# A change to a kernel

A Trainium2 kernel in Tile for eight cores. Each change is traced through the code before it is run; then its result is given, and at the end why.

## The inputs

From the reference program:

~~~python
D_MODEL = 2048
BATCH = 1
SEQ = 128
DEPTH = 1
DEC_BATCH = 1
DEC_SEQ = 128
PAST_LEN = 128
GRID_W = 64
NA_HEADS = 8
HEAD_DIM = 128
NA_WIDTH = NA_HEADS * HEAD_DIM
FOURIER_GROUPS = 4
FOURIER_GROUP_DIM = 256
FOURIER_WIDTH = FOURIER_GROUPS * FOURIER_GROUP_DIM
WIN_ROWS_MAX = 8
WIN_COLS = 16
N_GROUPS = 4
EXPERTS_PER_GROUP = 4
N_EXPERTS = N_GROUPS * EXPERTS_PER_GROUP
TOP_K_FINE = 2
EXPERT_HIDDEN = 512
N_MOD = 6
IN_WIDTH = FOURIER_WIDTH + 3 * NA_WIDTH + 2 * D_MODEL
Q_BLOCK = 128
EPS = 1e-6
NEG_INF = -1e30
kernel_name = "hybrid_fnet_natten_hmoe_diffusion_step"
_drawn_inputs = setup_float32
def setup_float32(seed: int = 0) -> dict:
    key = jax.random.key(0)
    ks = jax.random.split(key, 24)
    f32 = jnp.float32
    def nrm(k, shape, scale):
        return jax.random.normal(k, shape, f32) * scale
    cache_shape = (DEC_BATCH, DEPTH, PAST_LEN, NA_HEADS, HEAD_DIM)
    return {
        "x_prompt": nrm(ks[0], (BATCH, SEQ, D_MODEL), 1.0),
        "x_sample": nrm(ks[1], (DEC_BATCH, DEC_SEQ, D_MODEL), 1.0),
        "cache_k_ctx": nrm(ks[2], cache_shape, 1.0),
        "cache_v_ctx": nrm(ks[3], cache_shape, 1.0),
        "c": nrm(ks[4], (DEC_BATCH, D_MODEL), 1.0),
        "c_ctx": nrm(ks[5], (D_MODEL,), 1.0),
        "norm1_g": 1.0 + nrm(ks[6], (DEPTH, D_MODEL), 0.02),
        "norm2_g": 1.0 + nrm(ks[7], (DEPTH, D_MODEL), 0.02),
        "w_ada": nrm(ks[8], (DEPTH, D_MODEL, N_MOD * D_MODEL), 0.5 * D_MODEL ** -0.5),
        "b_ada": nrm(ks[9], (DEPTH, N_MOD * D_MODEL), 0.01),
        "w_in": nrm(ks[10], (DEPTH, D_MODEL, IN_WIDTH), D_MODEL ** -0.5),
        "b_in": nrm(ks[11], (DEPTH, IN_WIDTH), 0.01),
        "w_fourier": nrm(ks[12], (DEPTH, FOURIER_WIDTH, D_MODEL), FOURIER_WIDTH ** -0.5),
        "w_na_o": nrm(ks[13], (DEPTH, NA_WIDTH, D_MODEL), NA_WIDTH ** -0.5),
        "rpb": nrm(ks[14], (DEPTH, NA_HEADS, 2 * WIN_ROWS_MAX - 1, 2 * WIN_COLS - 1), 0.02),
        "w_out": nrm(ks[15], (DEPTH, D_MODEL, D_MODEL), D_MODEL ** -0.5),
        "w_router_group": nrm(ks[16], (DEPTH, D_MODEL, N_GROUPS), D_MODEL ** -0.5),
        "b_router_group": nrm(ks[17], (DEPTH, N_GROUPS), 0.01),
        "w_router_expert": nrm(ks[18], (DEPTH, D_MODEL, N_EXPERTS), D_MODEL ** -0.5),
        "b_router_expert": nrm(ks[19], (DEPTH, N_EXPERTS), 0.01),
        "w_exp_gate": nrm(ks[20], (DEPTH, N_EXPERTS, D_MODEL, EXPERT_HIDDEN), D_MODEL ** -0.5),
        "w_exp_up": nrm(ks[21], (DEPTH, N_EXPERTS, D_MODEL, EXPERT_HIDDEN), D_MODEL ** -0.5),
        "w_exp_down": nrm(ks[22], (DEPTH, N_EXPERTS, EXPERT_HIDDEN, D_MODEL), EXPERT_HIDDEN ** -0.5),
        "final_norm_g": 1.0 + nrm(ks[23], (D_MODEL,), 0.02),
    }
def setup_float32(seed=0):
    import zlib
    import numpy as np
    out = dict(_drawn_inputs(seed))
    spreads = {}
    factors = {'cache_k_ctx': 2.994,
     'norm1_g': 2.919,
     'norm2_g': 6.919,
     'b_ada': 4.295,
     'b_in': 6.191,
     'rpb': 8.0,
     'b_router_group': 8.0,
     'b_router_expert': 8.0,
     'final_norm_g': 2.877}
    for name, (base, spread) in spreads.items():
        noise = np.random.default_rng([zlib.crc32(name.encode()), seed]).standard_normal(out[name].shape)
        drawn = base * np.exp(spread * noise) if base else spread * noise
        out[name] = __import__('jax').numpy.asarray(drawn.astype(out[name].dtype))
    for name, factor in factors.items():
        out[name] = (out[name] * factor).astype(out[name].dtype)
    return out
def setup_inputs():
    return {k: jnp.asarray(v).astype(jnp.bfloat16) for k, v in setup_float32(0).items()}
~~~

## The kernel

This version passes the check below. Parts that the changes do not touch are left out, as marked.

~~~python
import numpy as np
import ml_dtypes
import concourse.bass as bass
from concourse.libnrt import TRN2_NUM_CORES_PER_NODE, PhysicalAddress, logical_to_physical_core_id
from concourse.replica_groups import get_dma_mask_from_physical
from concourse import mybir
BF = mybir.dt.bfloat16
F32 = mybir.dt.float32
F16 = mybir.dt.float16
I32 = mybir.dt.int32
AF = mybir.ActivationFunctionType
OP = mybir.AluOpType
AX = mybir.AxisListType
RG = [list(range(8))]
ALL = ("core_a", "core_b", "hbm")
D = 2048
CAP = 64
STEP = 64
EPS = 1e-6
DEPTH = 4
def input_shard_spec():
    return {
# ... lines 23 to 46 left out
    iota = np.broadcast_to(np.where(slot < STEP, slot - 256, 512)[None, :], (128, CAP))
# ... lines 48 to 54 left out
    pick = np.zeros((128, 40))
# ... lines 56 to 60 left out
        lo = (r % 2) * 128
# ... lines 62 to 65 left out
        np.concatenate(dft, axis=1).astype(np.float16),
    )
def kernel(tc, ins, outs):
    nc = tc.nc
    V, S, G, T = nc.vector, nc.scalar, nc.gpsimd, nc.tensor
# ... lines 71 to 80 left out
    ):
        def acc(shape, dt=F32):
            return pacc.tile(shape, dt, name="acc", tag="acc")
        def trp(shape, dt=BF):
            return ptr.tile(shape, dt, name="tr", tag="tr")
        def st(shape, dt, name):
            return sb.tile(shape, dt, name=name)
        def big(name, tag, dt=BF, n=4096):
            return sb.tile([128, n], dt, name=name, tag=tag, bufs=1)
        def t2(name):
            return sb.tile([128, 2, 256], F32, name=name, tag="t2", bufs=7)
        junk_ps = pjk.tile([128, 512], F32, name="junk_ps")
        def warm_pe(n, mov):
            for _ in range(n):
                T.matmul(out=junk_ps[:], lhsT=ident, rhs=mov, start=True, stop=True)
        wd_hist = []
        def wload(out, in_, cut=2):
            n = out.shape[1]
            for lo, hi in ((0, n * (cut - 1) // cut), (n * (cut - 1) // cut, n)):
                d = nc.sync.dma_start(out=out[:, lo:hi], in_=in_[:, lo:hi])
                if len(wd_hist) >= DEPTH:
                    tc.add_manual_dep(
                        d.ins, wd_hist[-DEPTH].ins.name,
                        mybir.DependencyInfo(mybir.DependencyClass.Sync, mybir.DependencyReason.DATA),
                        reason="throttle",
                    )
                wd_hist.append(d)
        def w8():
            return wp.tile([128, 4096], BF, name="w8", tag="w8", bufs=12)
        def bcast(c, k, dst, src):
            return c.remote_dma_broadcast_einops(dst, src, remote_sem=c.sems[k], repeat="R p f -> S p R f")
        def link(arm, src, dst):
            src, dst = (logical_to_physical_core_id(arm.logical - arm.logical % 8 + r) for r in (src, dst))
            return get_dma_mask_from_physical(src, dst), PhysicalAddress.from_phys(dst)
        def engines(arm, src, dst):
            return bin(link(arm, src, dst)[0]).count("1")
        def p2p(c, arm, peer, sem, out, in_):
            mask, to = link(arm, arm.logical % 8, peer)
            c.remote_dma(out, in_, remote_sem=sem, pid=to.pnc, routing_id=to.rid, dma_engine_mask=mask)
            return bin(mask).count("1")
        def to_rank0(c, arm, sem, slot, mine):
            rank = arm.logical % 8
            if rank:
                p2p(c, arm, 0, sem, slot(rank), mine)
            return 0 if rank else sum(engines(arm, r, 0) for r in range(1, 8))
        mod1 = st([128, 8, 2, 2, 2], F32, "mod1")
        bufA = st([128, 8, 512], BF, "bufA")
        rAll = st([128, 8, 47], F32, "rAll")
        fAll = bufA[:, :, 0:256].bitcast(F16)
        naAll = sb.tile([128, 8, 256], F16, name="naAll", tag="na", bufs=1)
        mAll = big("mAll", "eM", F16).rearrange("p (r f) -> p r f", r=8)
        pairIn = st([128, 5, 256], F16, "pairIn")
        C1 = tc.collective(replica_groups=RG, shared_outs=[mod1[:], naAll[:], mAll, fAll, rAll[:], pairIn[:]], sems=10)
        cc = C1.__enter__()
        cst = st([128, 684 + CAP], BF, "cst")
        c_in = st([128, 2, 16], BF, "c_in")
# ... lines 137 to 141 left out
        wload(x_sb[:, 1, :], ins["x_sample"][0])
        ident, tri, ones, flip = (cst[:, i * 128:(i + 1) * 128] for i in range(4))
        iota = cst[:, 512:512 + CAP]
        ebm = cst[:, 512 + CAP:640 + CAP].rearrange("p (b m) -> p b m", b=2)
        i4c = cst[:, 640 + CAP:644 + CAP]
        pick = cst[0:64, 644 + CAP:684 + CAP]
        b_in, b_ada = ins["b_in"], ins["b_ada"]
# ... lines 149 to 155 left out
        pad = st([128, 2, 2, 8], F32, "pad")
        mx = st([128, 2, 2, 8], F32, "mx")
        mi = st([128, 2, 2, 8], mybir.dt.uint32, "mi")
        V.memset(pad[:], -3.0e38)
        G.dma_start(out=rows[0:96, 0, :], in_=b_ada[0].rearrange("(r c) -> r c", c=128))
        G.tensor_tensor(out=warm[:], in0=warm[:], in1=mhalf[:], op=OP.pow)
# ... lines 162 to 164 left out
        def load_ada(s):
            t = w8().rearrange("p (j n) -> p j n", j=16)
            src = ins["w_ada"][0, :, 2048 * s:2048 * (s + 1)][:, bass.ds(pid * 256, 256)].rearrange("(p j) n -> p j n", p=128)
            for h in range(2):
                wload(t[:, h * 8:(h + 1) * 8], src[:, h * 8:(h + 1) * 8])
            wada[s] = t
# ... lines 171 to 175 left out
        brr = st([128, 20], BF, "brr")
        gfb = st([128, 256], BF, "gfb")
        wr = st([128, 2, 20], BF, "wr")
# ... lines 179 to 181 left out
        G.dma_start(out=rows[64:80, 1, :], in_=ins["norm1_g"][0].rearrange("(h c) -> h c", h=16))
        G.dma_start(out=rows[0:64, 1, :], in_=b_in[0].rearrange("(r c) -> r c", c=128))
        G.dma_start(out=rows[80:96, 1, :], in_=ins["norm2_g"][0].rearrange("(h c) -> h c", h=16))
        G.dma_start(out=cdf[:, 0:256], in_=dftc[:, 0:256])
        G.dma_start(out=cdf[:, 256:768], in_=dftc[:, 256:][:, bass.ds(pid * 512, 512)])
        G.dma_start(out=bvrow[:], in_=b_in[0:1, 3072:4096][:, bass.ds(two * 256, 256)])
        G.dma_start(out=kc_n[:], in_=ins["cache_k_ctx"][0, 0, :, 0, :])
# ... lines 189 to 205 left out
            src = w_in[0, bass.ds(par * 1024, 1024), 1024 * i:1024 * (i + 1)][:, bass.ds(two * 256, 256)].rearrange("(j p) n -> p j n", p=128)
            wload(t, src)
            wi[nm] = t
        nc.sync.dma_start(out=wr[:, :, 0:4], in_=ins["w_router_group"][0].rearrange("(h p) n -> p h n", h=2))
        nc.sync.dma_start(out=wr[:, :, 4:20], in_=ins["w_router_expert"][0].rearrange("(h p) n -> p h n", h=2))
        for i, nm in ((0, "ga"), (1, "gb")):
            t = w8().rearrange("p (j n) -> p j n", j=16)
            for h in range(2):
# ... lines 214 to 219 left out
        wload(wF, ins["w_fourier"][0].rearrange("(j p) n -> p j n", p=128))
        wN = fn[:, 2048:4096].rearrange("p (j n) -> p j n", j=8)
        wload(wN, ins["w_na_o"][0].rearrange("(j p) n -> p j n", p=128))
        nc.sync.dma_start(out=brr[:, 0:4], in_=ins["b_router_group"][0:1, :].broadcast_to([128, 4]))
        nc.sync.dma_start(out=brr[:, 4:20], in_=ins["b_router_expert"][0:1, :].broadcast_to([128, 16]))
        nc.sync.dma_start(out=gfb[:], in_=ins["final_norm_g"][:].unsqueeze(0).broadcast_to([128, 256]))
        for s in (3, 4, 2, 5):
            load_ada(s)
        wO = w8().rearrange("p (j n) -> p j n", j=16)
        src = ins["w_out"][0].rearrange("(j p) n -> p j n", p=128)
        for h in range(2):
            wload(wO[:, h * 8:(h + 1) * 8], src[:, h * 8:(h + 1) * 8])
        wg, wu = {}, {}
        def load_gu(name, dst, e):
            halves = []
            for h in range(2):
                t = w8().rearrange("p (j n) -> p j n", j=8)
                src = ins[name][0, e, 1024 * h:1024 * (h + 1), :].rearrange("(j p) n -> p j n", p=128)
                for i in range(2):
                    wload(t[:, i * 4:(i + 1) * 4], src[:, i * 4:(i + 1) * 4])
                halves.append(t)
            dst[e] = halves
# ... lines 242 to 248 left out
                cols = bass.ds((two + q) % 4 * 512, 512) if e else slice(q * 512, (q + 1) * 512)
                wload(t[:, q % 2], ins["w_exp_down"][0, e, :, cols].rearrange("(k p) n -> p k n", p=128), cut=4 if (e, q) == (1, 3) else 2)
                wdn[e, q] = t[:, q % 2]
        sh2r = st([128, 16, 128], F16, "sh2r")
        ind = st([128, 128], BF, "ind")
        mh = st([128, 16, 64], F16, "mh")
        cs = st([128, 2, 16], F16, "cs")
        S.activation(cs[:], c_in[:], AF.Silu)
        hT = big("hT", "eC", F16)
# ... lines 258 to 261 left out
        ident16 = st([128, 128], F16, "ident16")
        ident32 = st([128, 128], F32, "ident32")
# ... lines 264 to 286 left out
        modT = st([128, 6, 2, 2], F32, "modT")
        mod01 = st([128, 2, 2, 2], F32, "mod01")
        def ada(s, out):
            ps = trp([128, 2, 2], F32)
            for h in range(2):
                for j in range(16):
                    T.matmul(out=ps[:, h, :], lhsT=wada[s][:, j, h * 128:(h + 1) * 128], rhs=cs[:, :, j], start=(j == 0), stop=(j == 15))
            V.tensor_tensor(out=out, in0=ps[:], in1=rT[:, 8 + 2 * s:10 + 2 * s].unsqueeze(2).broadcast_to([128, 2, 2]), op=OP.add)
        ada(1, mod01[:, 1])
        ada(0, mod01[:, 0])
        inc = bcast(cc, 0, mod1[:].rearrange("p r s h b -> p r (s h b)"), mod01[:].rearrange("p s h b -> p (s h b)"))
        cc.wait_inc(cc.sems[0], inc, acquire=[mod1[:]])
        G.memset(mh[:], 0.0)
        G.memset(sh2r[:], 0.0)
        G.memset(ind[:], 0.0)
        xc = st([128, 2, 256], BF, "xc")
        V.tensor_copy(xc[:], x_sb[:, :, bass.ds(pid * 256, 256)])
        S.activation(warm[:], mhalf[:], AF.Exp)
# ... lines 305 to 315 left out
        V.tensor_scalar(out=hb[:], in0=rT[:, 4:8], scalar1=0.5, scalar2=None, op0=OP.mult)
# ... lines 317 to 334 left out
        def proj(nm, col):
            ps = acc([128, 256])
            for j in range(16):
                T.matmul(out=ps[:], lhsT=wi[nm][:, j, col * 128:(col + 1) * 128], rhs=hT[:, j, :], start=(j == 0), stop=(j == 15))
            return ps
        def evac(ps, out, bias, func=AF.Identity, scale=1.0):
            S.activation(out, ps[:], func, bias=bias, scale=scale)
        parts = sb.tile([128, 2048], F16, name="parts", tag="teT", bufs=1)
# ... lines 343 to 352 left out
        ps = acc([128, 2, 256])
# ... lines 354 to 364 left out
        for i, (lo, hi) in enumerate(((0, 2), (2, 4), (4, 5))):
            cc.wait_inc(cc.sems[7 + i], incs[i], acquire=[pairIn[:, lo:hi]])
        th = sb.tile([128, 2, 2, 256], F32, name="th", tag="ye", bufs=1)
        def gate(gi, h):
            evac(proj(("ga", "gb")[gi], h), th[:, gi, h, :], hb[:, 2 * gi + h:2 * gi + h + 1], AF.Tanh, 0.5)
# ... lines 370 to 377 left out
        Xf = sb.tile([128, 2, 256], F16, name="Xf", tag="Pw", bufs=1)
# ... lines 379 to 393 left out
        ps = trp([128, 128])
# ... lines 395 to 399 left out
        T.matmul(out=fl_ps[:], lhsT=flip, rhs=rpbw[:], start=True, stop=True)
# ... lines 401 to 406 left out
        cc.wait_inc(cc.sems[1], inc, acquire=[fAll])
        SC = 128 ** -0.5
# ... lines 409 to 434 left out
        V.tensor_tensor(out=v16[:], in0=own, in1=got, op=OP.add)
# ... lines 436 to 455 left out
        cc.wait_inc(cc.sems[2], inc, acquire=[naAll[:]])
        ps = trp([128, 128], F16)
        T.transpose(ps[:], kT[:, 0:128], ident16[:])
        S.activation(kv[:, 0, :], ps[:], AF.Copy)
        V.tensor_tensor(out=kv[:, 1:2, :], in0=own[:, 0:1], in1=got[:, 0:1], op=OP.add)
# ... lines 461 to 468 left out
        V.scalar_tensor_tensor(out=m1[:], in0=th[:, 0], scalar=1.0, in1=psA[:], op0=OP.add, op1=OP.mult)
        xcT = st([128, 2, 256], BF, "xcT")
        ps = trp([128, 2, 2, 128])
# ... lines 472 to 477 left out
        mT = st([128, 2, 256], F16, "mT")
# ... lines 479 to 484 left out
        yAll = sb.tile([128, 2, 8, 130], F32, name="yAll", tag="eC", bufs=1)
        kvAll = sb.tile([128, 2, 8, 128], BF, name="kvAll", tag="na", bufs=1)
        G.memset(yAll[:], 0.0)
        G.memset(kvAll[:], 0.0)
        G.tensor_copy(kvAll[:, :, 0, :], kv[:])
        ada(3, modT[:, 3])
        rpay = st([128, 47], F32, "rpay")
        V.memset(rpay[:, 42:43], 0.0)
        ps = trp([64, 1], F32)
        for b in range(2):
# ... lines 495 to 499 left out
        ps = acc([128, 2, 256])
# ... lines 501 to 503 left out
        S.activation(shB[:], ps[:], AF.Copy)
        cc.wait_inc(cc.sems[3], inc_m, acquire=[mAll])
        ada(4, modT[:, 4])
        G2 = st([128, 2, 2], F32, "G2")
        V.scalar_tensor_tensor(out=G2[:], in0=modT[:, 4], scalar=1.0, in1=rT[:, 20:22].unsqueeze(2).broadcast_to([128, 2, 2]), op0=OP.add, op1=OP.mult)
        ada(2, modT[:, 2])
        ga1h = st([128, 2, 2], F32, "ga1h")
        V.tensor_scalar(out=ga1h[:], in0=modT[:, 2], scalar1=0.5, scalar2=None, op0=OP.mult)
        ada(5, modT[:, 5])
        V.tensor_copy(rpay[:, 43:47], modT[:, 5].rearrange("p h b -> p (h b)"))
        x2T, xGT = t2("x2T"), t2("xGT")
        sq = st([128, 2, 256], BF, "sq")
        for h in range(2):
            psO = acc([128, 256])
            for j in range(16):
                T.matmul(out=psO[:], lhsT=wO[:, j, h * 128:(h + 1) * 128], rhs=mAll[:, j // 2, (j % 2) * 256:(j % 2 + 1) * 256], start=(j == 0), stop=(j == 15))
            for b in range(2):
                sl = slice(b * 128, (b + 1) * 128)
                V.scalar_tensor_tensor(out=x2T[:, h, sl], in0=psO[:, sl], scalar=ga1h[:, h, b:b + 1], in1=xcT[:, h, sl], op0=OP.mult, op1=OP.add)
                V.tensor_scalar(out=xGT[:, h, sl], in0=x2T[:, h, sl], scalar1=G2[:, h, b:b + 1], scalar2=None, op0=OP.mult)
            S.activation(sq[:, h, :], x2T[:, h, :], AF.Square)
        r_ps = trp([128, 2, 32], F32)
# ... lines 526 to 536 left out
            for b in range(2):
                T.transpose(xG_ps[:, b, h * 128:(h + 1) * 128], xGT[:, h, b * 128:(b + 1) * 128], ident32[:])
        S.activation(xGs[:], xG_ps[:], AF.Copy)
        x2 = sb.tile([128, 2, 2, 256], BF, name="x2", tag="t2", bufs=7)
        x2_ps = acc([128, 2, 256])
        for h in range(2):
            for b in range(2):
                T.transpose(x2_ps[:, b, h * 128:(h + 1) * 128], x2T[:, h, b * 128:(b + 1) * 128], ident32[:])
        S.activation(x2[:, :, 0, :], x2_ps[:], AF.Copy)
        V.tensor_tensor(out=x2[:, :, 1, :], in0=x2_ps[:], in1=x2[:, :, 0, :], op=OP.subtract)
        pick32 = st([64, 40], F32, "pick32")
        V.tensor_copy(pick32[:], pick)
        warm_pe(3, x2[:, 0].rearrange("p k f -> p (k f)"))
        cc.wait_inc(cc.sems[5], inc_r, acquire=[rAll[:]])
        sf = rAll[:, :, 0:42].rearrange("p r (b f) -> p b f r", b=2)
        rstd2 = st([128, 2, 1], F32, "rstd2")
        V.tensor_reduce(out=rstd2[:], in_=sf[:, :, 20:21, :], axis=AX.X, op=OP.add)
        V.tensor_scalar(out=rstd2[:], in0=rstd2[:], scalar1=1.0 / D, scalar2=EPS, op0=OP.mult, op1=OP.add)
        G.tensor_tensor(out=rstd2[:], in0=rstd2[:], in1=mhalf[:].unsqueeze(2), op=OP.pow)
        lwp = st([128, 1], F32, "lwp")
        V.tensor_reduce(out=lwp[:], in_=rAll[:, :, 42:43].rearrange("p r o -> p o r"), axis=AX.X, op=OP.add)
        lw_ps = trp([128, 2, 20], F32)
        T.matmul(out=lw_ps[:].rearrange("p b n -> p (b n)"), lhsT=lwp[0:64, :].broadcast_to([64, 128]), rhs=pick32[:], start=True, stop=True)
        raw = st([128, 2, 20], F32, "raw")
        V.tensor_reduce(out=raw[:], in_=sf[:, :, 0:20, :], axis=AX.X, op=OP.add)
        Lc = st([128, 2, 20], F32, "Lc")
        V.tensor_tensor(out=Lc[:], in0=lw_ps[:], in1=brr[:].unsqueeze(1).broadcast_to([128, 2, 20]), op=OP.add)
        S.activation(mh[:].rearrange("p (r h) m -> p r h m", h=2)[:, :, :, 32:34], rAll[:, :, 43:47].rearrange("p r (h b) -> p r h b", h=2), AF.Copy)
        C1.__exit__(None, None, None)
        for q in range(4):
            ps = trp([64, 4, 128], F32)
            for i in range(4):
                T.matmul(out=ps[:, i, :], lhsT=mh[:, 4 * q + i, :], rhs=ident16[:], start=True, stop=True)
            S.activation(sh2r[0:64, 4 * q:4 * q + 4, :], ps[:], AF.Copy)
        rx = big("rx", "eM", n=2048).rearrange("p (e r f) -> p e r f", e=2, r=8)
        teR = sb.tile([128, 8, 256], BF, name="teR", tag="teT", bufs=1)
        C2 = tc.collective(replica_groups=RG, shared_outs=[teR[:], rx[:, 0], rx[:, 1], yAll[:], kvAll[:]], sems=10)
        c2 = C2.__enter__()
        L = st([128, 2, 20], F32, "L")
        for b in range(2):
            V.scalar_tensor_tensor(out=L[:, b, :], in0=raw[:, b, :], scalar=rstd2[:, b, :], in1=Lc[:, b, :], op0=OP.mult, op1=OP.add)
            V.tensor_copy(pad[:, 0, b, 0:4], L[:, b, 0:4])
        hs = st([128, 2, 256], F16, "hs")
        for b in range(2):
            S.activation(xGs[:, b, :], xGs[:, b, :], AF.Copy, scale=rstd2[:, b, :])
            G.tensor_tensor(out=hs[:, b, :], in0=xGs[:, b, :], in1=shB[:, b, :], op=OP.add)
        warm_pe(4, x2[:, 0].rearrange("p k f -> p (k f)"))
        for b in range(2):
            V.max(out=mx[:, 0, b, :], in_=pad[:, 0, b, :])
            V.max_index(out=mi[:, 0, b, :], in_max=mx[:, 0, b, :], in_values=pad[:, 0, b, :])
        ohg = st([128, 2, 4], F32, "ohg")
        i4b = i4c.unsqueeze(1).broadcast_to([128, 2, 4])
        V.tensor_tensor(out=ohg[:], in0=i4b, in1=mi[:, 0, :, 0:1].broadcast_to([128, 2, 4]), op=OP.is_equal)
        fm = st([128, 2, 4, 4], F32, "fm")
        V.tensor_tensor(out=fm[:], in0=L[:, :, 4:20].rearrange("p b (g e) -> p b e g", g=4), in1=ohg[:].unsqueeze(2).broadcast_to([128, 2, 4, 4]), op=OP.mult)
        V.tensor_reduce(out=pad[:, 1, :, 0:4], in_=fm[:], axis=AX.X, op=OP.add)
        for b in range(2):
            V.max(out=mx[:, 1, b, :], in_=pad[:, 1, b, :])
            V.max_index(out=mi[:, 1, b, :], in_max=mx[:, 1, b, :], in_values=pad[:, 1, b, :])
        oh1 = st([128, 2, 4], F32, "oh1")
        V.tensor_tensor(out=oh1[:], in0=i4b, in1=mi[:, 1, :, 0:1].broadcast_to([128, 2, 4]), op=OP.is_equal)
        oh2 = st([128, 2, 4], F32, "oh2")
        V.tensor_tensor(out=oh2[:], in0=i4b, in1=mi[:, 1, :, 1:2].broadcast_to([128, 2, 4]), op=OP.is_equal)
        sel = st([128, 2, 4], F32, "sel")
        V.tensor_tensor(out=sel[:], in0=oh1[:], in1=oh2[:], op=OP.add)
        sel16 = st([128, 2, 4, 4], BF, "sel16")
        V.tensor_tensor(out=sel16[:], in0=sel[:].unsqueeze(2).broadcast_to([128, 2, 4, 4]), in1=ohg[:].unsqueeze(3).broadcast_to([128, 2, 4, 4]), op=OP.mult)
        self_ = sel16[:].rearrange("p b g e -> p b (g e)")
        pos_ps = trp([128, 3, 16], F32)
        T.matmul(out=pos_ps[:, 0, :], lhsT=tri, rhs=self_[:, 0, :], start=True, stop=True)
        T.matmul(out=pos_ps[:, 1, :], lhsT=tri, rhs=self_[:, 1, :], start=True, stop=False)
        T.matmul(out=pos_ps[:, 1, :], lhsT=ones, rhs=self_[:, 0, :], start=False, stop=True)
        T.matmul(out=pos_ps[:, 2, :], lhsT=ones, rhs=self_[:, 0, :], start=True, stop=False)
        T.matmul(out=pos_ps[:, 2, :], lhsT=ones, rhs=self_[:, 1, :], start=False, stop=True)
        P0 = st([128, 2, 2, CAP], BF, "P0")
        def onehot(P):
            V.tensor_tensor(out=P[:], in0=iota.unsqueeze(1).unsqueeze(1).broadcast_to([128, 2, 2, CAP]), in1=posm[:].unsqueeze(3).broadcast_to([128, 2, 2, CAP]), op=OP.is_equal)
        posa = st([128, 2, 16], F32, "posa")
        V.scalar_tensor_tensor(out=posa[:], in0=self_, scalar=-256.0, in1=pos_ps[:, 0:2, :], op0=OP.mult, op1=OP.add)
        def dispatch(c, k):
            Pw = sb.tile([128, 2, 8, 2, CAP], BF, name="Pw", tag="Pw", bufs=1)
            tps = [acc([128, 512]) for _ in range(4)]
            for b in range(2):
                V.tensor_tensor(out=Pw[:, b].rearrange("p r e c -> p (r e) c"), in0=iota.unsqueeze(1).broadcast_to([128, 16, CAP]), in1=posa[:, b].unsqueeze(2).broadcast_to([128, 16, CAP]), op=OP.is_equal)
                for i in range(4):
                    T.matmul(out=tps[i][:], lhsT=hs[:, b, (i % 2) * 128:(i % 2 + 1) * 128], rhs=Pw[:, b, 4 * (i // 2):4 * (i // 2) + 4].rearrange("p r e c -> p (r e c)"), start=(b == 0), stop=(b == 1))
            dsp = sb.tile([128, 8, 2, 2 * CAP], BF, name="dsp", tag="eB", bufs=1)
            for i in range(4):
                o = dsp[:, 4 * (i // 2):4 * (i // 2) + 4, i % 2, :]
                p = tps[i][:].rearrange("p (r f) -> p r f", r=4)
                if i % 2:
                    S.activation(o, p, AF.Copy)
                else:
                    V.tensor_copy(o, p)
            inc = c.remote_dma_broadcast_einops(teR[:], dsp[:].rearrange("p r h f -> p r (h f)"), remote_sem=c.sems[k], rearrange="R P S F -> S P R F")
            c.wait_inc(c.sems[k], inc, acquire=[teR[:]])
            return Pw
        Pw = dispatch(c2, 9)
        posm = st([128, 2, 2], F32, "posm")
        mine = bass.ds(pid * 2, 2)
        V.scalar_tensor_tensor(out=posm[:], in0=self_[:, :, mine], scalar=-256.0, in1=pos_ps[:, 0:2, mine], op0=OP.mult, op1=OP.add)
        onehot(P0)
        lgd = st([128, 2, 5], F32, "lgd")
        V.tensor_tensor(out=lgd[:, :, 0:4], in0=L[:, :, 0:4], in1=mx[:, 0, :, 0:1].broadcast_to([128, 2, 4]), op=OP.subtract)
        V.tensor_tensor(out=lgd[:, :, 4:5], in0=mx[:, 1, :, 1:2], in1=mx[:, 1, :, 0:1], op=OP.subtract)
        eg = st([128, 2, 5], F32, "eg")
        S.activation(eg[:], lgd[:], AF.Exp)
        psel = st([128, 2, 1], F32, "psel")
        V.tensor_reduce(out=psel[:], in_=eg[:, :, 0:4], axis=AX.X, op=OP.add)
        den = st([128, 2, 1], F32, "den")
        ex = st([128, 2, 1], F32, "ex")
        V.scalar_tensor_tensor(out=den[:], in0=eg[:, :, 4:5], scalar=1.0, in1=psel[:], op0=OP.add, op1=OP.mult)
        V.reciprocal(den[:], den[:])
        V.tensor_tensor(out=ex[:], in0=eg[:, :, 4:5], in1=den[:], op=OP.mult)
        c1 = st([128, 2, 4], F32, "c1")
        V.tensor_tensor(out=c1[:], in0=oh1[:], in1=den[:].broadcast_to([128, 2, 4]), op=OP.mult)
        c2_ = st([128, 2, 4], F32, "c2")
        V.tensor_tensor(out=c2_[:], in0=oh2[:], in1=ex[:].broadcast_to([128, 2, 4]), op=OP.mult)
        V.tensor_tensor(out=c1[:], in0=c1[:], in1=c2_[:], op=OP.add)
        cf = st([128, 2, 4, 4], F32, "cf")
        V.tensor_tensor(out=cf[:], in0=c1[:].unsqueeze(2).broadcast_to([128, 2, 4, 4]), in1=ohg[:].unsqueeze(3).broadcast_to([128, 2, 4, 4]), op=OP.mult)
# ... lines 658 to 660 left out
        V.tensor_reduce(out=cnt[:], in_=pos_ps[:, 2, :], axis=AX.X, op=OP.max)
        cnti = st([128, 1], I32, "cnti")
        V.tensor_copy(cnti[:], cnt[:])
        def moe(P, Pw, c, ks, base, first):
            ind_ps = trp([64, 128], F32)
            for b in range(2):
                T.matmul(out=ind_ps[:], lhsT=ebm[:, b, :], rhs=P[:, b].rearrange("p e c -> p (e c)"), start=(b == 0), stop=(b == 1))
            S.activation(ind[32:34, :], ind_ps[32:34, :], AF.Copy)
            if first:
                S.activation(warm[:], mhalf[:], AF.Silu)
            PwT = bufA[:].rearrange("p r (e b t) -> p e r b t", e=2, b=2)
            PwR = sb.tile([128, 2, 8, CAP], BF, name="PwR", tag="PwR", bufs=1)
# ... lines 673 to 677 left out
            hid = sb.tile([128, 2, 4, CAP], BF, name="hid", tag="hid", bufs=1)
            ye = sb.tile([128, 2, 8, 128], BF, name="ye", tag="ye", bufs=1)
            GA = sb.tile([128, 2, 8, 128], F16, name="GA", tag="eA", bufs=1)
            wsl = sb.tile([128, 2], F32, name="wsl", tag="wsl", bufs=1)
            def gates_of_slots(e):
                for i in range(2):
                    ps = acc([128, 512])
                    for h in range(2):
                        T.matmul(out=ps[h * CAP:(h + 1) * CAP, :], lhsT=ind[:, e * CAP:(e + 1) * CAP], rhs=sh2r[:, 8 * i + h:8 * i + 8:2, :], start=True, stop=True)
                    S.activation(GA[:, e, 4 * i:4 * i + 4, :], ps[:], AF.Copy)
            def weights_of_slots():
                ps = trp([128, 2], F32)
                for e in range(2):
                    for h in range(2):
                        for b in range(2):
                            T.matmul(out=ps[h * CAP:(h + 1) * CAP, e:e + 1], lhsT=P[:, b, e, :], rhs=cmy[:, b, e:e + 1], start=(b == 0), stop=(b == 1))
                V.tensor_copy(wsl[:], ps[:])
            def turn(e):
                for b in range(2):
                    ps = trp([128, 8, 128])
                    for r in range(8):
                        for h in range(2):
                            T.transpose(ps[h * CAP:(h + 1) * CAP, r, :], PwR[:, b, r, :] if e else Pw[:, b, r, 0, :], ident)
                    S.activation(PwT[:, e, :, b, :], ps[:], AF.Copy)
            def expert_in(e, nm, w):
                ps = acc([128, 4, CAP])
                for j in range(16):
                    for hb_ in range(4):
                        T.matmul(out=ps[:, hb_, :], lhsT=w[e][j // 8][:, j % 8, hb_ * 128:(hb_ + 1) * 128], rhs=teR[:, j // 2, (j % 2) * 128 + e * CAP:(j % 2) * 128 + (e + 1) * CAP], start=(j == 0 and hb_ == 0), stop=(j == 15 and hb_ == 3))
                return ps
            def glu(e, pg, pu):
                sg = sb.tile([128, 4, CAP], F32, name="sg", tag="sg", bufs=2)
                S.activation(sg[:], pg[:], AF.Silu)
                V.tensor_tensor(out=hid[:, e], in0=sg[:], in1=pu[:], op=OP.mult)
            def expert_out(e):
                for q in range(4):
                    yps = trp([128, 2, 128], F32)
                    for k in range(4):
                        for h in range(2):
                            T.matmul(out=yps[h * CAP:(h + 1) * CAP], lhsT=hid[:, e, k, :], rhs=wdn[e, q][:, k, :].rearrange("p (d h c) -> p d h c", d=2, h=2)[:, :, h, :], start=(k == 0), stop=(k == 3))
                    here = bass.ds((two + q) % 4 * 2, 2) if e else slice(2 * q, 2 * q + 2)
                    there = slice(2 * q, 2 * q + 2) if first else here
                    V.scalar_tensor_tensor(out=ye[:, e, there, :], in0=yps[:], scalar=wsl[:, e:e + 1], in1=GA[:, e, here, :], op0=OP.mult, op1=OP.mult)
            def send(e):
                inc = c.remote_dma_broadcast_einops(rx[:, e], ye[:, e], remote_sem=c.sems[ks[e]], rearrange="R P S F -> S P R F")
                c.wait_inc(c.sems[ks[e]], inc, acquire=[rx[:, e]])
            psM = []
            def combine(e, lo=0, hi=8):
                for b in range(2):
                    for r in range(lo, hi):
                        for h in range(2):
                            T.matmul(out=psM[b][h][:], lhsT=PwT[h * CAP:(h + 1) * CAP, e, r, b, :], rhs=rx[h * CAP:(h + 1) * CAP, e, r, :], start=False, stop=(e == 1 and r == 7))
# ... lines 730 to 774 left out
        def finish(c, k0, src, first):
            fm_ = yAll[:, :, 0] if first else t2("fmine")[:, :, 0:130]
            jk = sb.tile([128, 128], BF, name="jk", tag="jk", bufs=1)
# ... lines 778 to 794 left out
            rstd3 = sb.tile([128, 2], F32, name="rstd3", tag="rstd3", bufs=1)
# ... lines 796 to 805 left out
        def keep(p):
            t = t2("x3")
            for b in range(2):
                for h in range(2):
                    S.activation(t[:, b, h * 128:(h + 1) * 128], p[b][h][:], AF.Copy)
            return t
# ... lines 812 to 816 left out
        with tc.If(most > STEP):
            for i in range(3):
                xh = sb.tile([128, 2, 2, 256], BF, name="xh", tag="t2", bufs=7)
# ... lines 820 to 830 left out
~~~

## The check

Each version is built for the chip and then run in the instruction-level simulator with its race detector on. The run must end, and the outputs must be finite and agree with the reference within bounds. A version can fail by a data race, a semaphore race, a deadlock, NaN or inf, wrong values, a read of memory that it has not written, or a refusal by the build. The simulator fills memory that was never written with NaN and refuses most reads of bytes that still belong to an earlier tile. Tile gives a tile its slot at its first write; tiles of one tag take their slots in the order in which the code first writes them, while other ready work may be reordered; a deadlock over slots is found when the kernel is built. The race detector takes semaphore waits and drains, with what follows from them, as order. Queue order serves between TensorE's matmuls and transposes, except in the row-tile case below; on another engine it does not order a compute instruction's write after an earlier compute instruction's read, whatever the distance. It also counts as data races, when nothing orders them, two engines on one PSUM bank and 32-partition quadrant, reads included; two matmuls from different row tiles of one tiling mode into one bank and quadrant; and two Pool instructions in which different Q7 cores both read or both write the same 16 partitions, the cores being counted from each operand's start partition. A wait on an engine's compute instruction covers its earlier compute instructions. Most reads of SBUF or PSUM bytes last written under another tensor's name are refused, padding included.

## Change 1, to the kernel above

~~~diff
--- before.py
+++ after.py
@@ -125,12 +125,13 @@
             return 0 if rank else sum(engines(arm, r, 0) for r in range(1, 8))
         mod1 = st([128, 8, 2, 2, 2], F32, "mod1")
         bufA = st([128, 8, 512], BF, "bufA")
-        rAll = st([128, 8, 47], F32, "rAll")
+        rAll = st([128, 8, 43], F32, "rAll")
+        gAll = st([2, 8, 256], F16, "gAll")
         fAll = bufA[:, :, 0:256].bitcast(F16)
         naAll = sb.tile([128, 8, 256], F16, name="naAll", tag="na", bufs=1)
         mAll = big("mAll", "eM", F16).rearrange("p (r f) -> p r f", r=8)
         pairIn = st([128, 5, 256], F16, "pairIn")
-        C1 = tc.collective(replica_groups=RG, shared_outs=[mod1[:], naAll[:], mAll, fAll, rAll[:], pairIn[:]], sems=10)
+        C1 = tc.collective(replica_groups=RG, shared_outs=[mod1[:], naAll[:], mAll, fAll, rAll[:], gAll[:], pairIn[:]], sems=10)
         cc = C1.__enter__()
         cst = st([128, 684 + CAP], BF, "cst")
         c_in = st([128, 2, 16], BF, "c_in")
@@ -142,6 +143,8 @@
         wload(x_sb[:, 1, :], ins["x_sample"][0])
         ident, tri, ones, flip = (cst[:, i * 128:(i + 1) * 128] for i in range(4))
         iota = cst[:, 512:512 + CAP]
+        iota16 = st([128, CAP], F16, "iota16")
+        G.tensor_copy(iota16[:], iota)
         ebm = cst[:, 512 + CAP:640 + CAP].rearrange("p (b m) -> p b m", b=2)
         i4c = cst[:, 640 + CAP:644 + CAP]
         pick = cst[0:64, 644 + CAP:684 + CAP]
@@ -206,8 +209,8 @@
             src = w_in[0, bass.ds(par * 1024, 1024), 1024 * i:1024 * (i + 1)][:, bass.ds(two * 256, 256)].rearrange("(j p) n -> p j n", p=128)
             wload(t, src)
             wi[nm] = t
-        nc.sync.dma_start(out=wr[:, :, 0:4], in_=ins["w_router_group"][0].rearrange("(h p) n -> p h n", h=2))
-        nc.sync.dma_start(out=wr[:, :, 4:20], in_=ins["w_router_expert"][0].rearrange("(h p) n -> p h n", h=2))
+        nc.sync.dma_start(out=wr[:, :, 16:20], in_=ins["w_router_group"][0].rearrange("(h p) n -> p h n", h=2))
+        nc.sync.dma_start(out=wr[:, :, 0:16], in_=ins["w_router_expert"][0].rearrange("(h p) n -> p h n", h=2))
         for i, nm in ((0, "ga"), (1, "gb")):
             t = w8().rearrange("p (j n) -> p j n", j=16)
             for h in range(2):
@@ -220,15 +223,16 @@
         wload(wF, ins["w_fourier"][0].rearrange("(j p) n -> p j n", p=128))
         wN = fn[:, 2048:4096].rearrange("p (j n) -> p j n", j=8)
         wload(wN, ins["w_na_o"][0].rearrange("(j p) n -> p j n", p=128))
-        nc.sync.dma_start(out=brr[:, 0:4], in_=ins["b_router_group"][0:1, :].broadcast_to([128, 4]))
-        nc.sync.dma_start(out=brr[:, 4:20], in_=ins["b_router_expert"][0:1, :].broadcast_to([128, 16]))
+        nc.sync.dma_start(out=brr[:, 16:20], in_=ins["b_router_group"][0:1, :].broadcast_to([128, 4]))
+        nc.sync.dma_start(out=brr[:, 0:16], in_=ins["b_router_expert"][0:1, :].broadcast_to([128, 16]))
         nc.sync.dma_start(out=gfb[:], in_=ins["final_norm_g"][:].unsqueeze(0).broadcast_to([128, 256]))
-        for s in (3, 4, 2, 5):
+        for s in (3, 4, 2):
             load_ada(s)
         wO = w8().rearrange("p (j n) -> p j n", j=16)
         src = ins["w_out"][0].rearrange("(j p) n -> p j n", p=128)
         for h in range(2):
             wload(wO[:, h * 8:(h + 1) * 8], src[:, h * 8:(h + 1) * 8])
+        load_ada(5)
         wg, wu = {}, {}
         def load_gu(name, dst, e):
             halves = []
@@ -249,9 +253,7 @@
                 cols = bass.ds((two + q) % 4 * 512, 512) if e else slice(q * 512, (q + 1) * 512)
                 wload(t[:, q % 2], ins["w_exp_down"][0, e, :, cols].rearrange("(k p) n -> p k n", p=128), cut=4 if (e, q) == (1, 3) else 2)
                 wdn[e, q] = t[:, q % 2]
-        sh2r = st([128, 16, 128], F16, "sh2r")
-        ind = st([128, 128], BF, "ind")
-        mh = st([128, 16, 64], F16, "mh")
+        ind = st([2, 128], BF, "ind")
         cs = st([128, 2, 16], F16, "cs")
         S.activation(cs[:], c_in[:], AF.Silu)
         hT = big("hT", "eC", F16)
@@ -296,9 +298,6 @@
         ada(0, mod01[:, 0])
         inc = bcast(cc, 0, mod1[:].rearrange("p r s h b -> p r (s h b)"), mod01[:].rearrange("p s h b -> p (s h b)"))
         cc.wait_inc(cc.sems[0], inc, acquire=[mod1[:]])
-        G.memset(mh[:], 0.0)
-        G.memset(sh2r[:], 0.0)
-        G.memset(ind[:], 0.0)
         xc = st([128, 2, 256], BF, "xc")
         V.tensor_copy(xc[:], x_sb[:, :, bass.ds(pid * 256, 256)])
         S.activation(warm[:], mhalf[:], AF.Exp)
@@ -488,7 +487,7 @@
         G.memset(kvAll[:], 0.0)
         G.tensor_copy(kvAll[:, :, 0, :], kv[:])
         ada(3, modT[:, 3])
-        rpay = st([128, 47], F32, "rpay")
+        rpay = st([128, 43], F32, "rpay")
         V.memset(rpay[:, 42:43], 0.0)
         ps = trp([64, 1], F32)
         for b in range(2):
@@ -509,17 +508,23 @@
         ada(2, modT[:, 2])
         ga1h = st([128, 2, 2], F32, "ga1h")
         V.tensor_scalar(out=ga1h[:], in0=modT[:, 2], scalar1=0.5, scalar2=None, op0=OP.mult)
-        ada(5, modT[:, 5])
-        V.tensor_copy(rpay[:, 43:47], modT[:, 5].rearrange("p h b -> p (h b)"))
+        raw = st([128, 2, 24], F32, "raw")
+        Lc = st([128, 2, 24], F32, "Lc")
+        V.memset(raw[:], 0.0)
+        V.memset(Lc[:], -3.0e38)
+        pick32 = st([64, 40], F32, "pick32")
+        V.tensor_copy(pick32[:], pick)
         x2T, xGT = t2("x2T"), t2("xGT")
         sq = st([128, 2, 256], BF, "sq")
-        for h in range(2):
-            psO = acc([128, 256])
-            for j in range(16):
-                T.matmul(out=psO[:], lhsT=wO[:, j, h * 128:(h + 1) * 128], rhs=mAll[:, j // 2, (j % 2) * 256:(j % 2 + 1) * 256], start=(j == 0), stop=(j == 15))
+        psO = [acc([128, 256]) for _ in range(2)]
+        for lo, hi in ((0, 8), (8, 12), (12, 16)):
+            for h in range(2):
+                for j in range(lo, hi):
+                    T.matmul(out=psO[h][:], lhsT=wO[:, j, h * 128:(h + 1) * 128], rhs=mAll[:, j // 2, (j % 2) * 256:(j % 2 + 1) * 256], start=(j == 0), stop=(j == 15))
+        for h in range(2):
             for b in range(2):
                 sl = slice(b * 128, (b + 1) * 128)
-                V.scalar_tensor_tensor(out=x2T[:, h, sl], in0=psO[:, sl], scalar=ga1h[:, h, b:b + 1], in1=xcT[:, h, sl], op0=OP.mult, op1=OP.add)
+                V.scalar_tensor_tensor(out=x2T[:, h, sl], in0=psO[h][:, sl], scalar=ga1h[:, h, b:b + 1], in1=xcT[:, h, sl], op0=OP.mult, op1=OP.add)
                 V.tensor_scalar(out=xGT[:, h, sl], in0=x2T[:, h, sl], scalar1=G2[:, h, b:b + 1], scalar2=None, op0=OP.mult)
             S.activation(sq[:, h, :], x2T[:, h, :], AF.Square)
         r_ps = trp([128, 2, 32], F32)
@@ -537,68 +542,62 @@
             for b in range(2):
                 T.transpose(xG_ps[:, b, h * 128:(h + 1) * 128], xGT[:, h, b * 128:(b + 1) * 128], ident32[:])
         S.activation(xGs[:], xG_ps[:], AF.Copy)
+        ada(5, modT[:, 5])
+        gpay = st([2, 256], F16, "gpay")
+        ps = trp([2, 256], F32)
+        for h in range(2):
+            T.matmul(out=ps[:, h * 128:(h + 1) * 128], lhsT=modT[:, 5, h, :], rhs=ident32[:], start=True, stop=True)
+        S.activation(gpay[:], ps[:], AF.Copy)
+        inc_g = bcast(cc, 4, gAll[:], gpay[:])
         x2 = sb.tile([128, 2, 2, 256], BF, name="x2", tag="t2", bufs=7)
         x2_ps = acc([128, 2, 256])
         for h in range(2):
             for b in range(2):
                 T.transpose(x2_ps[:, b, h * 128:(h + 1) * 128], x2T[:, h, b * 128:(b + 1) * 128], ident32[:])
         S.activation(x2[:, :, 0, :], x2_ps[:], AF.Copy)
-        V.tensor_tensor(out=x2[:, :, 1, :], in0=x2_ps[:], in1=x2[:, :, 0, :], op=OP.subtract)
-        pick32 = st([64, 40], F32, "pick32")
-        V.tensor_copy(pick32[:], pick)
-        warm_pe(3, x2[:, 0].rearrange("p k f -> p (k f)"))
         cc.wait_inc(cc.sems[5], inc_r, acquire=[rAll[:]])
         sf = rAll[:, :, 0:42].rearrange("p r (b f) -> p b f r", b=2)
+        lwp = st([128, 1], F32, "lwp")
+        V.tensor_reduce(out=lwp[:], in_=rAll[:, :, 42:43].rearrange("p r o -> p o r"), axis=AX.X, op=OP.add)
+        lw_ps = trp([128, 2, 20], F32)
+        T.matmul(out=lw_ps[:].rearrange("p b n -> p (b n)"), lhsT=lwp[0:64, :].broadcast_to([64, 128]), rhs=pick32[:], start=True, stop=True)
         rstd2 = st([128, 2, 1], F32, "rstd2")
         V.tensor_reduce(out=rstd2[:], in_=sf[:, :, 20:21, :], axis=AX.X, op=OP.add)
         V.tensor_scalar(out=rstd2[:], in0=rstd2[:], scalar1=1.0 / D, scalar2=EPS, op0=OP.mult, op1=OP.add)
         G.tensor_tensor(out=rstd2[:], in0=rstd2[:], in1=mhalf[:].unsqueeze(2), op=OP.pow)
-        lwp = st([128, 1], F32, "lwp")
-        V.tensor_reduce(out=lwp[:], in_=rAll[:, :, 42:43].rearrange("p r o -> p o r"), axis=AX.X, op=OP.add)
-        lw_ps = trp([128, 2, 20], F32)
-        T.matmul(out=lw_ps[:].rearrange("p b n -> p (b n)"), lhsT=lwp[0:64, :].broadcast_to([64, 128]), rhs=pick32[:], start=True, stop=True)
-        raw = st([128, 2, 20], F32, "raw")
-        V.tensor_reduce(out=raw[:], in_=sf[:, :, 0:20, :], axis=AX.X, op=OP.add)
-        Lc = st([128, 2, 20], F32, "Lc")
-        V.tensor_tensor(out=Lc[:], in0=lw_ps[:], in1=brr[:].unsqueeze(1).broadcast_to([128, 2, 20]), op=OP.add)
-        S.activation(mh[:].rearrange("p (r h) m -> p r h m", h=2)[:, :, :, 32:34], rAll[:, :, 43:47].rearrange("p r (h b) -> p r h b", h=2), AF.Copy)
+        V.tensor_reduce(out=raw[:, :, 0:20], in_=sf[:, :, 0:20, :], axis=AX.X, op=OP.add)
+        V.tensor_tensor(out=Lc[:, :, 0:20], in0=lw_ps[:], in1=brr[:].unsqueeze(1).broadcast_to([128, 2, 20]), op=OP.add)
+        cc.wait_inc(cc.sems[4], inc_g, acquire=[gAll[:]])
         C1.__exit__(None, None, None)
-        for q in range(4):
-            ps = trp([64, 4, 128], F32)
-            for i in range(4):
-                T.matmul(out=ps[:, i, :], lhsT=mh[:, 4 * q + i, :], rhs=ident16[:], start=True, stop=True)
-            S.activation(sh2r[0:64, 4 * q:4 * q + 4, :], ps[:], AF.Copy)
         rx = big("rx", "eM", n=2048).rearrange("p (e r f) -> p e r f", e=2, r=8)
         teR = sb.tile([128, 8, 256], BF, name="teR", tag="teT", bufs=1)
         C2 = tc.collective(replica_groups=RG, shared_outs=[teR[:], rx[:, 0], rx[:, 1], yAll[:], kvAll[:]], sems=10)
         c2 = C2.__enter__()
-        L = st([128, 2, 20], F32, "L")
+        L = st([128, 2, 24], F32, "L")
         for b in range(2):
             V.scalar_tensor_tensor(out=L[:, b, :], in0=raw[:, b, :], scalar=rstd2[:, b, :], in1=Lc[:, b, :], op0=OP.mult, op1=OP.add)
-            V.tensor_copy(pad[:, 0, b, 0:4], L[:, b, 0:4])
         hs = st([128, 2, 256], F16, "hs")
         for b in range(2):
             S.activation(xGs[:, b, :], xGs[:, b, :], AF.Copy, scale=rstd2[:, b, :])
             G.tensor_tensor(out=hs[:, b, :], in0=xGs[:, b, :], in1=shB[:, b, :], op=OP.add)
         warm_pe(4, x2[:, 0].rearrange("p k f -> p (k f)"))
         for b in range(2):
-            V.max(out=mx[:, 0, b, :], in_=pad[:, 0, b, :])
-            V.max_index(out=mi[:, 0, b, :], in_max=mx[:, 0, b, :], in_values=pad[:, 0, b, :])
+            V.max(out=mx[:, 0, b, :], in_=L[:, b, 16:24])
+            V.max_index(out=mi[:, 0, b, :], in_max=mx[:, 0, b, :], in_values=L[:, b, 16:24])
         ohg = st([128, 2, 4], F32, "ohg")
         i4b = i4c.unsqueeze(1).broadcast_to([128, 2, 4])
         V.tensor_tensor(out=ohg[:], in0=i4b, in1=mi[:, 0, :, 0:1].broadcast_to([128, 2, 4]), op=OP.is_equal)
         fm = st([128, 2, 4, 4], F32, "fm")
-        V.tensor_tensor(out=fm[:], in0=L[:, :, 4:20].rearrange("p b (g e) -> p b e g", g=4), in1=ohg[:].unsqueeze(2).broadcast_to([128, 2, 4, 4]), op=OP.mult)
+        V.tensor_tensor(out=fm[:], in0=L[:, :, 0:16].rearrange("p b (g e) -> p b e g", g=4), in1=ohg[:].unsqueeze(2).broadcast_to([128, 2, 4, 4]), op=OP.mult)
         V.tensor_reduce(out=pad[:, 1, :, 0:4], in_=fm[:], axis=AX.X, op=OP.add)
         for b in range(2):
             V.max(out=mx[:, 1, b, :], in_=pad[:, 1, b, :])
             V.max_index(out=mi[:, 1, b, :], in_max=mx[:, 1, b, :], in_values=pad[:, 1, b, :])
-        oh1 = st([128, 2, 4], F32, "oh1")
-        V.tensor_tensor(out=oh1[:], in0=i4b, in1=mi[:, 1, :, 0:1].broadcast_to([128, 2, 4]), op=OP.is_equal)
-        oh2 = st([128, 2, 4], F32, "oh2")
-        V.tensor_tensor(out=oh2[:], in0=i4b, in1=mi[:, 1, :, 1:2].broadcast_to([128, 2, 4]), op=OP.is_equal)
+        oh12 = st([128, 2, 2, 4], F32, "oh12")
+        oh1, oh2 = oh12[:, :, 0], oh12[:, :, 1]
+        V.tensor_tensor(out=oh12[:], in0=i4c.unsqueeze(1).unsqueeze(1).broadcast_to([128, 2, 2, 4]), in1=mi[:, 1, :, 0:2].unsqueeze(3).broadcast_to([128, 2, 2, 4]), op=OP.is_equal)
         sel = st([128, 2, 4], F32, "sel")
-        V.tensor_tensor(out=sel[:], in0=oh1[:], in1=oh2[:], op=OP.add)
+        V.tensor_tensor(out=sel[:], in0=oh1, in1=oh2, op=OP.add)
         sel16 = st([128, 2, 4, 4], BF, "sel16")
         V.tensor_tensor(out=sel16[:], in0=sel[:].unsqueeze(2).broadcast_to([128, 2, 4, 4]), in1=ohg[:].unsqueeze(3).broadcast_to([128, 2, 4, 4]), op=OP.mult)
         self_ = sel16[:].rearrange("p b g e -> p b (g e)")
@@ -608,16 +607,17 @@
         T.matmul(out=pos_ps[:, 1, :], lhsT=ones, rhs=self_[:, 0, :], start=False, stop=True)
         T.matmul(out=pos_ps[:, 2, :], lhsT=ones, rhs=self_[:, 0, :], start=True, stop=False)
         T.matmul(out=pos_ps[:, 2, :], lhsT=ones, rhs=self_[:, 1, :], start=False, stop=True)
+        V.tensor_tensor(out=x2[:, :, 1, :], in0=x2_ps[:], in1=x2[:, :, 0, :], op=OP.subtract)
         P0 = st([128, 2, 2, CAP], BF, "P0")
         def onehot(P):
             V.tensor_tensor(out=P[:], in0=iota.unsqueeze(1).unsqueeze(1).broadcast_to([128, 2, 2, CAP]), in1=posm[:].unsqueeze(3).broadcast_to([128, 2, 2, CAP]), op=OP.is_equal)
-        posa = st([128, 2, 16], F32, "posa")
+        posa = st([128, 2, 16], F16, "posa")
         V.scalar_tensor_tensor(out=posa[:], in0=self_, scalar=-256.0, in1=pos_ps[:, 0:2, :], op0=OP.mult, op1=OP.add)
         def dispatch(c, k):
             Pw = sb.tile([128, 2, 8, 2, CAP], BF, name="Pw", tag="Pw", bufs=1)
             tps = [acc([128, 512]) for _ in range(4)]
             for b in range(2):
-                V.tensor_tensor(out=Pw[:, b].rearrange("p r e c -> p (r e) c"), in0=iota.unsqueeze(1).broadcast_to([128, 16, CAP]), in1=posa[:, b].unsqueeze(2).broadcast_to([128, 16, CAP]), op=OP.is_equal)
+                V.tensor_tensor(out=Pw[:, b].rearrange("p r e c -> p (r e) c"), in0=iota16[:].unsqueeze(1).broadcast_to([128, 16, CAP]), in1=posa[:, b].unsqueeze(2).broadcast_to([128, 16, CAP]), op=OP.is_equal)
                 for i in range(4):
                     T.matmul(out=tps[i][:], lhsT=hs[:, b, (i % 2) * 128:(i % 2 + 1) * 128], rhs=Pw[:, b, 4 * (i // 2):4 * (i // 2) + 4].rearrange("p r e c -> p (r e c)"), start=(b == 0), stop=(b == 1))
             dsp = sb.tile([128, 8, 2, 2 * CAP], BF, name="dsp", tag="eB", bufs=1)
@@ -637,7 +637,7 @@
         V.scalar_tensor_tensor(out=posm[:], in0=self_[:, :, mine], scalar=-256.0, in1=pos_ps[:, 0:2, mine], op0=OP.mult, op1=OP.add)
         onehot(P0)
         lgd = st([128, 2, 5], F32, "lgd")
-        V.tensor_tensor(out=lgd[:, :, 0:4], in0=L[:, :, 0:4], in1=mx[:, 0, :, 0:1].broadcast_to([128, 2, 4]), op=OP.subtract)
+        V.tensor_tensor(out=lgd[:, :, 0:4], in0=L[:, :, 16:20], in1=mx[:, 0, :, 0:1].broadcast_to([128, 2, 4]), op=OP.subtract)
         V.tensor_tensor(out=lgd[:, :, 4:5], in0=mx[:, 1, :, 1:2], in1=mx[:, 1, :, 0:1], op=OP.subtract)
         eg = st([128, 2, 5], F32, "eg")
         S.activation(eg[:], lgd[:], AF.Exp)
@@ -649,9 +649,9 @@
         V.reciprocal(den[:], den[:])
         V.tensor_tensor(out=ex[:], in0=eg[:, :, 4:5], in1=den[:], op=OP.mult)
         c1 = st([128, 2, 4], F32, "c1")
-        V.tensor_tensor(out=c1[:], in0=oh1[:], in1=den[:].broadcast_to([128, 2, 4]), op=OP.mult)
+        V.tensor_tensor(out=c1[:], in0=oh1, in1=den[:].broadcast_to([128, 2, 4]), op=OP.mult)
         c2_ = st([128, 2, 4], F32, "c2")
-        V.tensor_tensor(out=c2_[:], in0=oh2[:], in1=ex[:].broadcast_to([128, 2, 4]), op=OP.mult)
+        V.tensor_tensor(out=c2_[:], in0=oh2, in1=ex[:].broadcast_to([128, 2, 4]), op=OP.mult)
         V.tensor_tensor(out=c1[:], in0=c1[:], in1=c2_[:], op=OP.add)
         cf = st([128, 2, 4, 4], F32, "cf")
         V.tensor_tensor(out=cf[:], in0=c1[:].unsqueeze(2).broadcast_to([128, 2, 4, 4]), in1=ohg[:].unsqueeze(3).broadcast_to([128, 2, 4, 4]), op=OP.mult)
@@ -665,7 +665,7 @@
             ind_ps = trp([64, 128], F32)
             for b in range(2):
                 T.matmul(out=ind_ps[:], lhsT=ebm[:, b, :], rhs=P[:, b].rearrange("p e c -> p (e c)"), start=(b == 0), stop=(b == 1))
-            S.activation(ind[32:34, :], ind_ps[32:34, :], AF.Copy)
+            S.activation(ind[:], ind_ps[0:2, :], AF.Copy)
             if first:
                 S.activation(warm[:], mhalf[:], AF.Silu)
             PwT = bufA[:].rearrange("p r (e b t) -> p e r b t", e=2, b=2)
@@ -683,7 +683,7 @@
                 for i in range(2):
                     ps = acc([128, 512])
                     for h in range(2):
-                        T.matmul(out=ps[h * CAP:(h + 1) * CAP, :], lhsT=ind[:, e * CAP:(e + 1) * CAP], rhs=sh2r[:, 8 * i + h:8 * i + 8:2, :], start=True, stop=True)
+                        T.matmul(out=ps[h * CAP:(h + 1) * CAP, :], lhsT=ind[:, e * CAP:(e + 1) * CAP], rhs=gAll[:, 4 * i:4 * i + 4, h * 128:(h + 1) * 128], start=True, stop=True)
                     S.activation(GA[:, e, 4 * i:4 * i + 4, :], ps[:], AF.Copy)
             def weights_of_slots():
                 ps = trp([128, 2], F32)
@@ -711,7 +711,7 @@
                 V.tensor_tensor(out=hid[:, e], in0=sg[:], in1=pu[:], op=OP.mult)
             def expert_out(e):
                 for q in range(4):
-                    yps = trp([128, 2, 128], F32)
+                    yps = trp([128, 2, 128], F32) if e else acc([128, 2, 128])
                     for k in range(4):
                         for h in range(2):
                             T.matmul(out=yps[h * CAP:(h + 1) * CAP], lhsT=hid[:, e, k, :], rhs=wdn[e, q][:, k, :].rearrange("p (d h c) -> p d h c", d=2, h=2)[:, :, h, :], start=(k == 0), stop=(k == 3))
~~~

### Trace

**Step 1. The hunks in order.**
- `rAll` shrinks to [128, 8, 43]. A new shared out `gAll` [2, 8, 256] F16 joins C1.
- `iota16` is a fp16 copy of `iota` made on Pool.
- `wr` and `brr` put experts in columns 0:16 and groups in 16:20.
- `load_ada(5)` moves after the `wO` loads, in the `w8` ring.
- `sh2r` and `mh` go. `ind` becomes [2, 128], and three Pool memsets go.
- `rpay` becomes 43 wide.
- `raw` and `Lc` become 24 wide with memsets. `pick32` moves up.
- `psO` becomes two acc tiles with interleaved groups.
- `ada(5)` moves later. `gpay` is built by two matmuls and broadcast on `cc.sems[4]`.
- The low half of `x2` is written later, and `warm_pe(3, ...)` goes.
- `lwp` and `lw_ps` move up, and a wait on sems[4] is added.
- `L` becomes 24 wide, and `pad[:, 0]` is no longer copied into.
- `oh1` and `oh2` become views of `oh12`.
- `posa` becomes F16, and dispatch compares it with `iota16`.
- `ind` is taken from `ind_ps[0:2]`, and the gate matmul reads `gAll`.
- `yps` for e=0 moves to the acc tag.

**Step 2. rAll and rpay.** The payload was 42 + 1 + 4 columns and is now 42 + 1 = 43. `sf` reads 0:42 and `lwp` reads 42:43. The four dropped columns fed only `mh`, which is gone. The widths agree. The sender of `inc_r` is left out.

**Step 3. iota16.** Does anything write `cst` before `G.tensor_copy(iota16[:], iota)`? The load is in left-out lines, probably among those just before it. The values are slot − 256, −256 to −193, exact in both bf16 and fp16. SBUF operands are legal on Pool.

**Step 4. Router order.** `wr`, `brr`, `raw`, `Lc` and `L` all carry experts first. `fm` reads `L[:, :, 0:16]` as (g e), and `lgd` reads 16:20. The `lwp` path goes through `pick`, which is partly left out. If it selects (b, n) by index, the permutation is carried through unchanged.

**Step 5. The padded L.** Columns 20:24 are raw 0 times `rstd2` plus −3.0e38, so they stay finite. `V.max` over `L[:, b, 16:24]` sees four logits and four −3.0e38 values, the contents that `pad[:, 0]` held before. `pad[:, 1]` keeps its memset. Both memsets come before the narrower writes, and columns 0:20 are written in full before `L` reads them.

**Step 6. Interleaved psO.** Do the two groups clear each other's written bits? `psO = [acc([128, 256]) for _ in range(2)]` gives two live tiles, hence two banks. The Trainium skill's PSUM page limits a start's clearing to its own bank and quadrants. For h=0, j runs 0..7, 8..11, 12..15, with start at 0 and stop at 15. The same holds for h=1. Sixteen terms reach each bank.

**Step 7. gpay.** `lhsT=modT[:, 5, h, :]` is [128, 2] and `ident32` is [128, 128], so row b, column h·128+p receives modT[p, 5, h, b]. The second start clears only bits, and neither half accumulates afterwards, so the data of the first half stays. ScalarE reads PSUM and writes SBUF, which is legal. `gAll` rank r, column h·128+c matches `gAll[:, 4*i:4*i+4, h*128:(h+1)*128]`, giving N = 512 and K = 2. Sems[4] has no other printed user. Other users would be in left-out lines. The wait with `acquire=[gAll[:]]` precedes `C1.__exit__`.

**Step 8. ind from rows 0:2.** Are rows 0 and 1 of `ind_ps` the per-batch indicators? That depends on columns 0 and 1 of `ebm`, and the constant is left out. No verdict rests on it. All of `ind` [2, 128] is written before its use.

**Step 9. The moved x2 write.** The tile is `x2 = sb.tile([128, 2, 2, 256], BF, ..., tag="t2", bufs=7)`, indexed (b, k, f). Which bytes exist after the first write? `S.activation(x2[:, :, 0, :], x2_ps[:], AF.Copy)` fills k = 0 only: for b = 0, elements 0..255 of each partition, bytes 0..511.

The k = 1 half is filled by `V.tensor_tensor(out=x2[:, :, 1, :], ..., op=OP.subtract)`, which now stands after the `pos_ps` matmuls.

Between the two stands an unchanged line: `warm_pe(4, x2[:, 0].rearrange("p k f -> p (k f)"))`. `x2[:, 0]` is [128, 2, 256], both k. Its 512 columns include k = 1, bytes 512..1023, as the moving operand of four matmuls.

Could these run after the subtract? Code order makes the subtract a write after that read, so Tile orders the subtract behind the warm matmuls. No schedule reverses that. The deleted `warm_pe(3, ...)` read the same range. The remaining call used to come after the subtract and now comes before it.

Does another line write those bytes under this name? Only the two `x2` writes are printed in that interval. The slot is one of seven t2 slots of 2048 bytes, shared with `x2T`, `xGT` and others. So bytes 512..1023 hold either an earlier t2 tile's data or the NaN fill. That the product goes to the unused `junk_ps` does not excuse the read. Finding: the PE reads unwritten bytes.

**Step 10. posa in F16.** −256 plus counts up to 256 are integers within fp16's exact range. `is_equal` against `iota16` keeps the same matches. The fp32 `posm` path is unchanged.

**Step 11. oh12.** `mi[:, 1, :, 0:2].unsqueeze(3)` broadcasts to [128, 2, 2, 4]. Slice 0 equals the old `oh1` and slice 1 the old `oh2`.

**Step 12. yps on acc.** The tile is 1 KiB in one bank, and h picks column halves 0 and 64 with the same K rows. Whether `psM` holds acc slots at that point is in left-out lines, so an acc deadlock can be neither shown nor dismissed. The e = 1 pass keeps trp.

**Step 13. Weighing.** The read in step 9 is certain on every schedule, on all cores, and precedes dispatch. The unseen matters (`ebm` rows, acc slots, sems[4]) are only possible faults. The expected failure is a refused read of `x2[:, 0, 1, :]` by the first of the four warm matmuls, as bytes never written under that name. NaN is the lesser alternative.

Verdict before the run: it reads memory that it has not written, or goes out of bounds (chance of passing: 4 in 100).

### Result

The version read memory that it had not written, or went out of bounds.

~~~text
concourse.bass_interp.WorkerFailure: Worker process crashed during simulation: 2 (exit code 1), 4 (exit code 1), 5 (exit code 1), 7 (exit code 1), 8 (exit code 1)
Worker 2 raised RuntimeError: Attempt to read data for sbuf tensor x2_1418 (id: 115) accessed memory that's partially uninitialized
(The other workers' errors are in this exception's `raised`, and on stderr.)
~~~

## Trying a fix

Step 9 found this fault. The message's x2_1418 is its tile `x2`, partially uninitialized because only k = 0 was written when `warm_pe(4, ...)` read bytes 0 to 1023 of each partition. Worker 2 raised the error shown; workers 1, 4, 5, 7 and 8 crashed too.

~~~diff
--- before.py
+++ after.py
@@ -581,5 +581,5 @@
             S.activation(xGs[:, b, :], xGs[:, b, :], AF.Copy, scale=rstd2[:, b, :])
             G.tensor_tensor(out=hs[:, b, :], in0=xGs[:, b, :], in1=shB[:, b, :], op=OP.add)
-        warm_pe(4, x2[:, 0].rearrange("p k f -> p (k f)"))
+        warm_pe(4, x2[:, :, 0, :])
         for b in range(2):
             V.max(out=mx[:, 0, b, :], in_=L[:, b, 16:24])
~~~

`x2[:, :, 0, :]` is [128, 2, 256], the 512 columns that ScalarE has written, so the late subtract can stay. A three-dimensional strided moving operand against a two-dimensional output is the form the gate matmul already used with `sh2r`. The risk is a fault hidden behind this one: columns 0 and 1 of the unprinted `ebm` may not hold the indicators. It weighs moderately. Chance of passing: 72 in 100.

The patched version passed the check.

The pass confirms that the read of unwritten bytes was the fault, and settles the forecast's guesses about `ebm` and `yps` for the check; the patched version was not run on a chip. The patch cures it and keeps the late subtract. Moving the subtract back above `warm_pe` would also do, but gives up that delay. The try's "workers 1, 4, 5, 7 and 8" is false: the message lists 2, 4, 5, 7 and 8.

## Why change 1 failed

The rule is the check's: for most reads, a matmul's `rhs` here included, bytes must be written under the tensor's own name before they are read. Before the change, the subtract stood directly after the copy and so ahead of every warm matmul on `x2`.

The result goes to `junk_ps` with `start=True`, and no printed line reads it. By the printed code a chip would only multiply stale bytes into scratch.

The trace in hindsight. Step 9 decided it and holds: it found that the moved subtract alone fills k = 1, and closed off reordering by Tile's write-after-read dependence. Naming the first warm matmul as reader, as step 13 does, is likely; the message gives only the tensor.

Steps 3, 4, 8 and 12 rested on left-out lines: the load of `cst`, the content of `pick`, columns 0 and 1 of `ebm`, and the slots of `psM`. Step 7 left other users of `sems[4]` open. The patched version keeps all of these edits, so its pass settles them for the check, though no run tested them alone.

To carry over. When a write to part of a tile is moved later, look for every read that touches that part, reads of the whole tile among them, left between the old and the new place, warm-up matmuls with discarded results included.
